# A change to a kernel

A Trainium2 kernel in raw Bass. Each change is traced through the code before it is run; then its result is given, and at the end why.

## The inputs

From the reference program:

~~~python
D_MODEL = 1024
BATCH = 1
SEQ = 1024
DEPTH = 2
DEC_BATCH = 8
DEC_SEQ = 8
PAST_LEN = 1024
PAGE_SIZE = 128
N_A_LAYERS = DEPTH // 2
N_B_LAYERS = DEPTH - N_A_LAYERS
N_HEADS = 16
HEAD_DIM = D_MODEL // N_HEADS
CONV_WIDTH = 3
D_FF = -(-8 * D_MODEL // (3 * 256)) * 256
PLE_DIM = 256
Q_BLOCK = 128
EPS = 1e-6
FORGET_BIAS_INIT = 3.0
kernel_name = "yoco_shortconv_forgetting_attn_step"
_drawn_inputs = setup_inputs
def setup_inputs(seed: int = 0) -> dict:
    key = jax.random.key(seed)
    ks = jax.random.split(key, 28)
    n_pages = PAST_LEN // PAGE_SIZE
    n_used = DEC_BATCH * n_pages
    n_pool = n_used + n_used // 4
    def nrm(k, shape, scale):
        return jax.random.normal(k, shape, jnp.float32) * scale
    return {
        'x_prompt': nrm(ks[0], (BATCH, SEQ, D_MODEL), 1.0),
        'x_sample': nrm(ks[1], (DEC_BATCH, DEC_SEQ, D_MODEL), 1.0),
        'state_conv': nrm(ks[2], (N_A_LAYERS, DEC_BATCH, CONV_WIDTH - 1, D_MODEL), 1.0),
        'cache_k': nrm(ks[3], (n_pool, PAGE_SIZE, N_HEADS, HEAD_DIM), 1.0),
        'cache_v': nrm(ks[4], (n_pool, PAGE_SIZE, N_HEADS, HEAD_DIM), 1.0),
        'cache_logf': jax.nn.log_sigmoid(FORGET_BIAS_INIT + nrm(ks[5], (n_pool, PAGE_SIZE, N_HEADS), 1.0)),
        'page_table': jax.random.permutation(ks[6], n_pool)[:n_used].reshape(DEC_BATCH, n_pages).astype(jnp.int32),
        'p_prompt': nrm(ks[7], (DEPTH, BATCH, SEQ, PLE_DIM), 1.0),
        'p_sample': nrm(ks[8], (DEPTH, DEC_BATCH, DEC_SEQ, PLE_DIM), 1.0),
        'norm_g': 1.0 + nrm(ks[9], (DEPTH, 4, D_MODEL), 0.02),
        'w_in': nrm(ks[10], (N_A_LAYERS, D_MODEL, 3 * D_MODEL), D_MODEL ** -0.5),
        'w_conv': nrm(ks[11], (N_A_LAYERS, CONV_WIDTH, D_MODEL), CONV_WIDTH ** -0.5),
        'w_out': nrm(ks[12], (N_A_LAYERS, D_MODEL, D_MODEL), D_MODEL ** -0.5),
        'g_kv': 1.0 + nrm(ks[13], (D_MODEL,), 0.02),
        'w_k': nrm(ks[14], (D_MODEL, D_MODEL), D_MODEL ** -0.5),
        'w_v': nrm(ks[15], (D_MODEL, D_MODEL), D_MODEL ** -0.5),
        'w_f': nrm(ks[16], (D_MODEL, N_HEADS), D_MODEL ** -0.5),
        'b_f': FORGET_BIAS_INIT + nrm(ks[17], (N_HEADS,), 0.1),
        'w_q': nrm(ks[18], (N_B_LAYERS, D_MODEL, D_MODEL), D_MODEL ** -0.5),
        'w_o': nrm(ks[19], (N_B_LAYERS, D_MODEL, D_MODEL), D_MODEL ** -0.5),
        'w_gate': nrm(ks[20], (DEPTH, D_MODEL, D_FF), D_MODEL ** -0.5),
        'w_up': nrm(ks[21], (DEPTH, D_MODEL, D_FF), D_MODEL ** -0.5),
        'w_down': nrm(ks[22], (DEPTH, D_FF, D_MODEL), D_FF ** -0.5),
        'w_ple': nrm(ks[23], (DEPTH, PLE_DIM, D_MODEL), PLE_DIM ** -0.5),
        'w_ple_gate': nrm(ks[24], (DEPTH, D_MODEL, D_MODEL), D_MODEL ** -0.5),
    }
def setup_inputs(seed=0):
    import zlib
    import numpy as np
    out = dict(_drawn_inputs(seed))
    spreads = {}
    factors = {'g_kv': 2.74}
    for name, (base, spread) in spreads.items():
        noise = np.random.default_rng([zlib.crc32(name.encode()), seed]).standard_normal(out[name].shape)
        drawn = base * np.exp(spread * noise) if base else spread * noise
        out[name] = __import__('jax').numpy.asarray(drawn.astype(out[name].dtype))
    for name, factor in factors.items():
        out[name] = (out[name] * factor).astype(out[name].dtype)
    return out
~~~

## The kernel

This version passes the check below. Parts that the changes do not touch are left out, as marked.

~~~python
from contextlib import ExitStack
import concourse.bass as bass
from concourse import mybir
F32 = mybir.dt.float32
F32R = mybir.dt.float32r
I32 = mybir.dt.int32
ALU = mybir.AluOpType
ACT = mybir.ActivationFunctionType
AX_X = mybir.AxisListType.X
ds = bass.ds
P = 128
D = 1024
C = D // P
SEQ = 1024
NB, NQ = 8, 8
NS = NB * NQ
T = SEQ + NS
# ... lines 18 to 25 left out
NT = len(TILES)
# ... lines 27 to 31 left out
SLAB0, BLK0 = {}, {}
_s = _b = 0
for _name, _ns, _nb in STAGES:
    SLAB0[_name], BLK0[_name] = _s, _b
# ... lines 36 to 41 left out
POST = [("post", 0), ("post", 1), ("post", 2)]
STEP0 = {"n_in": 0, "n_ffn0": 3, "n_kv": 6, "n_ffn1": 9}
XS0 = {"in": 0, "ffn0": 3, "pg0": 6, "kvq": 9, "o": 12, "ffn1": 15, "pg1": 18}
# ... lines 45 to 51 left out
A_H, A_XH, A_XL, A_Y, A_G = (B0 + i * REG for i in range(5))
# ... lines 53 to 57 left out
def trunk(nc, ins, outs):
# ... lines 59 to 68 left out
    xs_hi = sb("xs_hi", [P, C, T], F32R, A_XH)
    xs_lo = sb("xs_lo", [P, C, T], F32R, A_XL)
# ... lines 71 to 98 left out
    pT_hi = sb("pT_hi", [P, 2, T], F32R, A_G)
    pT_lo = sb("pT_lo", [P, 2, T], F32R, A_G + 8704)
    wp_hi = sb("wp_hi", [P, 2, 1024], F32R, A_G + 17408)
# ... lines 102 to 179 left out
    with ExitStack() as ctx:
        psum = ctx.enter_context(nc.psum_tensor("psum", [P, 8, 512], F32))
        def sem(name):
            return ctx.enter_context(nc.semaphore(name))
        def acc(b, t):
            return psum[:, 3 * (b % 2) + t, 0:TILES[t][1]]
# ... lines 186 to 189 left out
        acc_ready = sem("acc_ready")
# ... lines 191 to 202 left out
        h_ready = sem("h_ready")
        xs_hi_ready, xs_ready = sem("xs_hi_ready"), sem("xs_ready")
# ... lines 205 to 299 left out
        def _(sp):
# ... lines 301 to 350 left out
            sp.wait_ge(acc_ready, NT * (BLK0["v"] + 8))
# ... lines 352 to 357 left out
            for g in range(H):
# ... lines 359 to 363 left out
                if g == 2:
                    sp.wait_ge(acc_free, ACCS + NT * (BLK0["v"] + 8))
# ... lines 366 to 388 left out
        def _(pool):
# ... lines 390 to 436 left out
            def ffn(layer):
                pool.wait_ge(h_dve, 6 * layer + 6)
                pool.memset(y[:, :, :], 0.0).then_inc(y_zero, 1)
                pool.wait_ge(acc_ready, NT * (BLK0[f"pp{layer}"] - C))
# ... lines 441 to 453 left out
            pool.wait_ge(acc_free, ACCS + NT * (BLK0["k"] + 8))
# ... lines 455 to 468 left out
            pool.wait_ge(acc_ready, NT * (BLK0["v"] + 8))
            def load_head(g):
# ... lines 471 to 475 left out
                for half in range(2):
                    part = slice(DH * half, DH * half + DH)
# ... lines 478 to 556 left out
        def _(act_e):
# ... lines 558 to 573 left out
            def hi_run(n, count, gain=None):
                for j in range(n, n + count):
                    hi(j, gain)
            def block_squares(name, src, m, done, count):
                act_e.wait_ge(done, count)
# ... lines 579 to 583 left out
            def norm(name, seq, xs0, raw_split=False):
                s0, pending = STEP0[name], None
                for k, (kind, t) in enumerate(seq):
                    s = s0 + k
                    t0, n = TILES[t]
                    if kind == "post" or name == "n_kv":
                        act_e.wait_ge(post_sum, 3 * PQ[name] + t + 1)
                    else:
                        if name in HR0:
                            act_e.wait_ge(h_ready, HR0[name] + t + 1)
                        for j in range(4):
                            q = SQ0[name] + 4 * t + j
                            act_e.wait_ge(sq_used, q + 1)
                            A(sqp[q % 2][:, :, 0:n], h[:, 2 * j:2 * j + 2, t0:t0 + n], ACT.Square)\
                                .then_inc(sq_ready, 1)
                        act_e.wait_ge(sq_used, 2 + SQ0[name] + 4 * t + 4)
                    A(psum[:, 6 + s % 2, 0:n], psum[:, 6 + s % 2, 0:n], ACT.Sqrt, bias=eps_c[:, :], scale=1.0 / D)\
                        .then_inc(std_ready, 1)
                    if pending is not None:
                        pending()
                        pending = None
                    if kind == "pre":
                        def pending(s=s, t=t, t0=t0, n=n):
                            act_e.wait_ge(rb_used, s + 1)
                            A(xs_hi[:, :, t0:t0 + n], xn[t % 2][:, :, 0:n], ACT.Copy).then_inc(xs_hi_ready, 1)
                    elif raw_split:
                        def pending(t=t, t0=t0, n=n):
                            act_e.wait_ge(h_ready, HR0[name] + t + 1)
                            A(xs_hi[:, :, t0:t0 + n], h[:, :, t0:t0 + n], ACT.Copy).then_inc(xs_hi_ready, 1)
                if pending is not None:
                    pending()
            def joint(name, y_, squares, post_row, pre_row, ffn_slab):
                b, n0, b0 = JOINT[name], SLAB0[name], BLK0[name]
                def take(m, t):
                    t0, n = TILES[t]
                    act_e.wait_ge(acc_ready, ready(b0 + m, t))
# ... lines 620 to 622 left out
                    A(dst[:, t0:t0 + n], acc(b0 + m, t), ACT.Square).then_inc(tile_squared, 1)
                    A(y_[:, m, t0:t0 + n], acc(b0 + m, t), ACT.Copy, scale=vecT[:, m, post_row:post_row + 1])\
                        .then_inc(acc_free, 1)
                def high(t, half):
                    t0, n = TILES[t]
                    act_e.wait_ge(h_dve, 6 * b + 2 * t + half + 1)
                    for c in range(4 * half, 4 * half + 4):
                        ins = A(xs_hi[:, c, t0:t0 + n], h[:, c, t0:t0 + n], ACT.Copy,
# ... lines 631 to 697 left out
            norm("n_in", PRE, XS0["in"])
# ... lines 699 to 711 left out
            def ffn(layer):
                name = f"ffn{layer}"
                n0, b0 = SLAB0[name], BLK0[name]
# ... lines 715 to 733 left out
                def down(n, i=None, squares=False):
# ... lines 735 to 737 left out
                    else:
                        for m in range(C):
                            block_squares(f"n_ffn{layer}", y, m, acc_free, ACCS + NT * (b0 + 124 + m + 1))
# ... lines 741 to 748 left out
            def ple(layer):
                for tb, (t0, n) in enumerate(TOKB):
                    q = layer * NTB + tb
                    act_e.wait_ge(p_tr, q + 1)
                    A(pT_hi[:, :, t0:t0 + n], psum[:, tb % 6, 0:2 * P].rearrange("p (c t) -> p c t", c=2)[:, :, 0:n],
                      ACT.Copy).then_inc(p_hi_ready, 1)
                for u in range(2):
                    n = SLAB0[f"pp{layer}"] + u
                    act_e.wait_ge(raw_landed[n % RAWS], 16 * (n // RAWS + 1))
                    A(wp_hi[:, u, :], raw[n % RAWS][:, :], ACT.Copy).then_inc(hi_ready, 1)
                hi_run(SLAB0[f"pg{layer}"], 1)
                norm(f"n_ffn{layer}", POST, XS0[f"pg{layer}"], raw_split=True)
                n0, b0 = SLAB0[f"pg{layer}"], BLK0[f"pg{layer}"]
                def split_hi(t):
                    t0, n = TILES[t]
                    act_e.wait_ge(ple_added, NT * (C - 1) + t + 1)
                    A(xs_hi[:, :, t0:t0 + n], h[:, :, t0:t0 + n], ACT.Copy).then_inc(xs_hi_ready, 1)
                for m in range(C):
# ... lines 767 to 769 left out
                    for t, (t0, n) in enumerate(TILES):
                        q = (layer * C + m) * NT + t
                        act_e.wait_ge(acc_ready, NT * (b0 + 2 * m + 1) + t + 1)
                        if q >= NT:
                            act_e.wait_ge(ple_added, q + 1 - NT)
                        A(act[:, t0:t0 + n], acc(b0 + 2 * m + 1, t), ACT.Sigmoid).then_inc(ple_sig, 1)
# ... lines 776 to 785 left out
            norm("n_kv", POST, XS0["kvq"])
# ... lines 787 to 807 left out
            act_e.wait_ge(acc_free, ACCS + NT * (BLK0["v"] + 8))
# ... lines 809 to 848 left out
            def page_half(pg, count):
                act_e.wait_ge(st_ready, count)
# ... lines 851 to 858 left out
            def sample_probT(b, count):
                act_e.wait_ge(spv_done, b * (NPG + 1) + NPG + 1)
                act_e.wait_ge(st_ready, count + 1)
                A(sprobT[:, 0:4, :], psum[:, 4, :].rearrange("p (c t) -> p c t", c=4), ACT.Copy).then_inc(st_act, 1)
                act_e.wait_ge(st_ready, count + 3)
# ... lines 864 to 869 left out
            def next_in(b, count):
                act_e.wait_ge(st_ready, count + 1)
# ... lines 872 to 874 left out
                for pg in range(4):
                    page_half(pg, count + (3 + 2 * pg))
# ... lines 877 to 900 left out
            for t, (t0, n) in enumerate(TILES):
                A(xs_hi[:, :, t0:t0 + n], qo[:, :, t0:t0 + n], ACT.Copy).then_inc(xs_hi_ready, 1)
# ... lines 903 to 909 left out
        def _(dve):
# ... lines 911 to 913 left out
            def lo(n, gain=None, i=None, per=0):
# ... lines 915 to 919 left out
                else:
                    for c in range(C):
                        k = slice(c * P, (c + 1) * P)
# ... lines 923 to 925 left out
            def lo_run(n, count, gain=None):
                for j in range(n, n + count):
                    lo(j, gain)
            def tile_ready(blk, t, last=False, two=False, second=0):
                dve.wait_ge(acc_ready, ready(blk, t, two, second))
                if last:
                    dve.sem_inc(slab_used, 1)
            def norm(name, seq, ysrc, post_row, pre_row, xs0, raw_split=False):
                s0, pending = STEP0[name], None
                for k, (kind, t) in enumerate(seq):
                    s = s0 + k
                    t0, n = TILES[t]
                    rb = psum[:, 6 + s % 2, 0:n]
                    dve.wait_ge(std_ready, s + 1)
                    V.reciprocal(rb, rb).then_inc(rb_ready, 1)
                    if kind == "pre" and t == 2:
                        dve.wait_ge(xs_ready, xs0 + 1)
                    dve.wait_ge(rb_ready, s + 1)
                    for c in range(C):
                        if kind == "post":
                            ins = V.scalar_tensor_tensor(ysrc[:, c, t0:t0 + n], ysrc[:, c, t0:t0 + n],
                                                         vecT[:, c, post_row:post_row + 1], rb, ALU.mult, ALU.mult)
                        elif pre_row is not None:
                            ins = V.scalar_tensor_tensor(xn[t % 2][:, c, 0:n], h[:, c, t0:t0 + n],
                                                         vecT[:, c, pre_row:pre_row + 1], rb, ALU.mult, ALU.mult)
                        else:
                            ins = V.tensor_tensor(xn[t % 2][:, c, 0:n], h[:, c, t0:t0 + n], rb, ALU.mult)
                    ins.then_inc(rb_used, 1)
                    if kind == "post":
                        dve.wait_ge(rb_used, s + 1)
                        V.tensor_tensor(h[:, :, t0:t0 + n], h[:, :, t0:t0 + n], ysrc[:, :, t0:t0 + n], ALU.add)\
                            .then_inc(h_ready, 1)
                    if pending is not None:
                        pending()
                        pending = None
                    if kind == "pre" or raw_split:
                        src = xn[t % 2][:, :, 0:n] if kind == "pre" else h[:, :, t0:t0 + n]
                        def pending(t=t, t0=t0, n=n, src=src):
                            dve.wait_ge(xs_hi_ready, xs0 + t + 1)
                            V.tensor_tensor(xs_lo[:, :, t0:t0 + n], src, xs_hi[:, :, t0:t0 + n].bitcast(F32),
                                            ALU.subtract).then_inc(xs_ready, 1)
                if pending is not None:
                    pending()
# ... lines 969 to 997 left out
            norm("n_in", PRE, None, None, ROW_G + 0, XS0["in"])
            V.memset(cup[:, 0:2], 0.0).then_inc(conv_step, 1)
            with dve.Fori(0, C // 2) as i:
                for u in range(2):
# ... lines 1002 to 1013 left out
                    for part, dst in enumerate((bgate, zconv)):
                        lo(3 * u + part + 1, None, i, 6)
                        for t, (t0, n) in enumerate(TILES):
                            tile_ready(blk + part, t, t == NT - 1)
                            copy(f(dst[:, mm, t0:t0 + n]), acc(3 * u + part, t)).then_inc(acc_free, 1)
# ... lines 1019 to 1021 left out
                    for t, (t0, n) in enumerate(TILES):
                        tile_ready(blk + 2, t, t == NT - 1)
                        np_ = min(t0 + n, SEQ) - t0
                        ins = V.tensor_tensor(cup[:, 2 + t0:2 + t0 + np_], f(zconv[:, mm, t0:t0 + np_]),
                                              acc(3 * u + 2, t)[:, 0:np_], ALU.mult)
                        if np_ < n:
                            step(ins)
                            ins = V.tensor_tensor(cup_s[:, :, 2:], f(zconv[:, mm, SEQ:T]).rearrange("p (b t) -> p b t", b=NB),
                                                  acc(3 * u + 2, t)[:, np_:n].rearrange("p (b t) -> p b t", b=NB), ALU.mult)
# ... lines 1031 to 1059 left out
            def plain(name, dst, gain_next, scale=None, gain=None, squares=None, after=None, skip=0,
                      scale_of=None):
                n0, b0 = SLAB0[name], BLK0[name]
                for m in range(C):
# ... lines 1064 to 1069 left out
                    for t, (t0, n) in enumerate(TILES):
# ... lines 1071 to 1073 left out
                        if scale is None:
                            V.tensor_copy(dst[:, m, t0:t0 + n], acc(b0 + m, t)).then_inc(acc_free, 1)
                        else:
                            V.scalar_tensor_tensor(dst[:, m, t0:t0 + n], acc(b0 + m, t), scale, rbB[:, t0:t0 + n],
# ... lines 1078 to 1088 left out
            def joint(name, y_, squares, pre_row, xs0):
                b, n0, b0 = JOINT[name], SLAB0[name], BLK0[name]
# ... lines 1091 to 1097 left out
                def scaled(t, half):
                    t0, n = TILES[t]
                    k = slice(4 * half, 4 * half + 4)
# ... lines 1101 to 1104 left out
                def added(t, half):
                    t0, n = TILES[t]
                    k = slice(4 * half, 4 * half + 4)
                    dve.wait_ge(y_scaled, 6 * b + 2 * t + half + 1)
                    V.tensor_tensor(h[:, k, t0:t0 + n], h[:, k, t0:t0 + n], y_[:, k, t0:t0 + n], ALU.add).then_inc(h_dve, 1)
                def low(t):
                    t0, n = TILES[t]
                    dve.wait_ge(xs_hi_ready, xs0 + t + 1)
                    for c in range(C):
                        ins = V.scalar_tensor_tensor(xs_lo[:, c, t0:t0 + n], h[:, c, t0:t0 + n],
                                                     vecT[:, c, pre_row:pre_row + 1],
                                                     xs_hi[:, c, t0:t0 + n].bitcast(F32), ALU.mult, ALU.subtract)
# ... lines 1117 to 1146 left out
            joint("out", y_mix, psq, ROW_G + 2, XS0["ffn0"])
            def ffn(layer):
                name = f"ffn{layer}"
                n0, b0, c0 = SLAB0[name], BLK0[name], layer * 22
                def gate_up(slab, blk, chunk, par, i=None, first=False):
                    for j in range(2):
                        two = first and j == 0
                        if not first:
                            lo(slab + 2 * j + 1, None, i, 12)
                        for t, (t0, n) in enumerate(TILES):
                            if two:
                                if t == 1:
                                    tile_ready(blk, 2, True, True)
                                    lo(slab + 2)
# ... lines 1161 to 1164 left out
                            V.tensor_tensor(act[:, t0:t0 + n], acc(2 * j, t), rbB[:, t0:t0 + n], ALU.mult)\
# ... lines 1166 to 1176 left out
                        if two:
                            lo(slab + 3)
                        else:
                            lo(slab + 2 * j + 2, None, i, 12)
                        dve.wait_ge(acc_free, blk * NT + (ACCS + (2 * j + 1) * NT))
                        for t in range(NT + 1):
                            if t < NT:
# ... lines 1184 to 1186 left out
                                V.tensor_tensor(act[:, t0:t0 + n], act[:, t0:t0 + n], acc(2 * j + 1, t), ALU.mult)\
# ... lines 1188 to 1196 left out
                def down(slab, blk, i=None, squares=None):
                    for s in range(2):
                        if s == 0:
                            lo(slab + 1, None, i, 12)
                        elif not squares:
                            lo(slab + 2, None, i, 12)
                        if s == 0:
                            dve.wait_ge(acc_free, blk * NT + ACCS)
                        for m in range(4):
                            for t, (t0, n) in enumerate(TILES):
                                tile_ready(blk + 4 * s + m, t, m == 3 and t == NT - 1)
                                yy = y[:, 4 * s + m, t0:t0 + n]
                                V.tensor_tensor(yy, yy, acc(m, t), ALU.add).then_inc(acc_free, 1)
# ... lines 1210 to 1220 left out
                down(n0 + 64, b0 + 124, None, f"n_ffn{layer}")
            def ple(layer):
                for tb, (t0, n) in enumerate(TOKB):
                    dve.wait_ge(p_hi_ready, layer * NTB + tb + 1)
                    V.tensor_tensor(pT_lo[:, :, t0:t0 + n],
                                    psum[:, tb % 6, 0:2 * P].rearrange("p (c t) -> p c t", c=2)[:, :, 0:n],
                                    pT_hi[:, :, t0:t0 + n].bitcast(F32), ALU.subtract).then_inc(p_ready, 1)
                for u in range(2):
                    n = SLAB0[f"pp{layer}"] + u
                    dve.wait_ge(hi_ready, n + 1)
                    V.tensor_tensor(wp_lo[:, u, :], raw[n % RAWS][:, :], wp_hi[:, u, :].bitcast(F32), ALU.subtract)\
# ... lines 1232 to 1235 left out
                dve.wait_ge(acc_free, ACCS + NT * BLK0[f"pg{layer}"])
                norm(f"n_ffn{layer}", POST, y, ROW_G + 4 * layer + 3, None, XS0[f"pg{layer}"], raw_split=True)
                n0, b0 = SLAB0[f"pg{layer}"], BLK0[f"pg{layer}"]
                def split_lo(t):
                    t0, n = TILES[t]
                    dve.wait_ge(ple_added, NT * (C - 1) + t + 1)
                    dve.wait_ge(xs_hi_ready, XS0["kvq"] + t + 1)
                    V.tensor_tensor(xs_lo[:, :, t0:t0 + n], h[:, :, t0:t0 + n], xs_hi[:, :, t0:t0 + n].bitcast(F32),
                                    ALU.subtract).then_inc(xs_ready, 1)
                for m in range(C):
                    if n0 + m + 1 < SLABS:
                        lo_run(n0 + m + 1, 1, ROW_KV if n0 + m + 1 == SLAB0["k"] else None)
                    for t, (t0, n) in enumerate(TILES):
# ... lines 1249 to 1252 left out
                        V.tensor_tensor(act[:, t0:t0 + n], act[:, t0:t0 + n], acc(b0 + 2 * m, t), ALU.mult)\
# ... lines 1254 to 1364 left out
            def page_half(pg, count):
                dve.wait_ge(st_ready, count)
# ... lines 1367 to 1384 left out
                V.tensor_tensor(sstat[:, 5:6], sstat[:, 3:4], sstat[:, 4:5], ALU.add).then_inc(sp_step, 1)
                dve.wait_ge(sp_step, b * 4 + 3)
                V.reciprocal(sstat[:, 6:7], sstat[:, 5:6]).then_inc(sp_step, 1)
            def sample_out(b, count):
                dve.wait_ge(spv_done, b * (NPG + 1) + NPG + 1)
                dve.wait_ge(st_ready, count + 2)
                V.tensor_copy(sprobT[:, 4:8, :], psum[:, 5, :].rearrange("p (c t) -> p c t", c=4)).then_inc(st_dve, 1)
                dve.wait_ge(spv_done, b * (NPG + 1) + 2 * (NPG + 1))
                V.tensor_scalar(o_rows[:, :], psum[:, 7, 0:2 * P], sstat[:, 6:7], None, ALU.mult).then_inc(so_rows, 1)
            def out_back(b):
                dve.wait_ge(so_tr, b + 1)
                cols = ds(b * NQ + SEQ, NQ)
                for i in range(2):
                    copy(qo_pairs(DH, P, i, cols), po_pairs(DH, P, i)).then_inc(so_taken, 1)
            def next_in(b, par, count, act_count, dve_count):
                dve.wait_ge(st_ready, count + 2)
                if not (isinstance(b, int) and b == 0):
                    dve.wait_ge(cum_ready, b)
                V.tensor_copy(lf_pageT[:, 512:1024], psum[0:H, 5, :]).then_inc(st_dve, 1)
                for pg in range(4):
                    page_half(pg, count + (4 + 2 * pg))
                    if pg == 0:
                        dve.wait_ge(st_act, act_count + 2)
                        dve.wait_ge(st_dve, dve_count + 2)
                        V.tensor_tensor_scan(cum[:, :], one16[:, :].broadcast_to([H, NK]), lf_pageT[:, :], 0.0,
                                             ALU.mult, ALU.add).then_inc(cum_ready, 1)
                    elif pg == 1:
                        dve.wait_ge(cum_ready, b + 1)
                        V.tensor_scalar(cum_new[par][:, :], fsum_new[:, :], cum[:, NK - 1:NK], None, ALU.add)\
                            .then_inc(fb_ready, 1)
                    if pg == 0 and not (isinstance(b, int) and b < 2):
                        out_back(b - 2)
            def sequence(b, par, first, last):
                n0 = st_before(b)[0]
                for pg in range(4, 8):
                    page_half(pg, n0 + (2 * (pg - 4) + 2))
                    if pg == 4 and not first:
                        sample_max(b - 1, 1 - par)
                    elif pg == 6 and not first:
                        row_sums(b - 1)
                if not last:
                    queries(b + 1, 1 - par)
                if not first:
                    sample_out(b - 1, n0 + 8)
                if not last:
                    next_in(b + 1, 1 - par, *st_mid(b, first))
            dve.wait_ge(qbd_zero, 2)
            queries(0, 0)
            next_in(0, 0, 3, 2, 1)
            sequence(0, 0, True, False)
            with dve.Fori(0, NB // 2 - 1) as i:
                sequence(i * 2 + 1, 1, False, False)
                sequence(i * 2 + 2, 0, False, False)
            sequence(NB - 1, 1, False, True)
            out_back(NB - 2)
            sample_max(NB - 1, 1)
            row_sums(NB - 1)
            sample_out(NB - 1, 21 * NB)
            lo_run(SLAB0["o"], 1)
            out_back(NB - 1)
            for t, (t0, n) in enumerate(TILES):
                dve.wait_ge(xs_hi_ready, XS0["o"] + t + 1)
                if t == 0:
                    dve.wait_ge(so_taken, 4 * NB)
                V.tensor_tensor(xs_lo[:, :, t0:t0 + n], qo[:, :, t0:t0 + n], xs_hi[:, :, t0:t0 + n].bitcast(F32),
                                ALU.subtract).then_inc(xs_ready, 1)
            joint("o", y, psq_att, ROW_G + 6, XS0["ffn1"])
            ffn(1)
            ple(1)
            dve.wait_ge(ple_added, 2 * C * NT)
            for tb in range(NTB):
                row(TR_Y, tb)
        @block.tensor
        def _(pe):
            M = nc.tensor.matmul
            def three(out, wh, wl, xh, xl, first, last):
                M(out, wh, xh, start=first, stop=False)
                M(out, wh, xl, start=False, stop=False)
                return M(out, wl, xh, start=False, stop=last)
            def slab(n, i=None, per=0):
# ... lines 1465 to 1471 stand in the diff
                    for c in range(C):
# ... lines 1473 to 1478 stand in the diff
                        wh, _ = weights(sl, slice(c * P, (c + 1) * P))
                        ins = M(out, wh, xl[:, c, t0:t0 + n], start=False, stop=c == C - 1)
                    ins.then_inc(acc_ready, 1)
            def block8(blk, par, sl, xh, xl, xs0=None, after_tile=None):
                for t, (t0, n) in enumerate(TILES):
                    pe.wait_ge(acc_free, blk * NT + (t + 1))
                    if xs0 is not None:
                        tile_in_parts([(acc(par, t), sl)], xh, xl, xs0, t)
                    else:
                        for c in range(C):
                            wh, wl = weights(sl, slice(c * P, (c + 1) * P))
                            ins = three(acc(par, t), wh, wl, xh[:, c, t0:t0 + n], xl[:, c, t0:t0 + n],
                                        c == 0, c == C - 1)
                        ins.then_inc(acc_ready, 1)
                    if after_tile:
                        after_tile(par, t)
            def transposes_in(tr0, src_of):
                for tb, (t0, n) in enumerate(TOKB):
                    g = tr0 + tb
                    if g >= 3:
                        pe.wait_ge(tr_act, g - 2)
                        pe.wait_ge(tr_dve, g - 2)
                    for half in range(2):
                        for c in range(4):
                            ins = src_of(tb, t0, n, half, c, 2 * (g % 3) + half)
                        ins.then_inc(tr_ready, 1)
            def norm(name, seq, take=None):
                all_ones = ones[:, 0:1].broadcast_to([P, P])
                for k, (kind, t) in enumerate(seq):
                    if take is not None and k not in take:
                        continue
                    s = STEP0[name] + k
                    t0, n = TILES[t]
                    if s >= 2:
                        pe.wait_ge(rb_used, s - 1)
                    out = psum[:, 6 + s % 2, 0:n]
                    if kind == "post" or name == "n_kv":
                        pe.wait_ge(psq_added, 7 * PQ[name] + 7)
                        M(out, all_ones, SSUM[name][:, t0:t0 + n], start=True, stop=True).then_inc(post_sum, 1)
                        continue
                    for j in range(4):
                        q = SQ0[name] + 4 * t + j
                        pe.wait_ge(sq_ready, q + 1)
                        M(out, all_ones, sqp[q % 2][:, 0, 0:n], start=j == 0, stop=False)
                        M(out, all_ones, sqp[q % 2][:, 1, 0:n], start=False, stop=j == 3).then_inc(sq_used, 1)
            pe.sem_inc(sq_used, 2)
            pe.wait_ge(consts, 4)
            def x_in(tb, t0, n, half, c, bank):
                src = x_nat[:, tb, :] if tb < 8 else xs_nat[:, :]
                if half == 0 and c == 0:
                    pe.wait_ge(x_landed[tb], 16)
                f0 = (4 * half + c) * P
                return nc.tensor.transpose(psum[:, bank, c * P:c * P + n], src[:, f0:f0 + P], ident[0:n, 0:n])
            transposes_in(TR_X, x_in)
            pe.wait_ge(vec_landed, 64)
            for c in range(C):
                ins = nc.tensor.transpose(psum[:, 6, c * NVEC:(c + 1) * NVEC], vec_nat[:, c * P:(c + 1) * P],
                                          ident[0:NVEC, 0:NVEC])
            ins.then_inc(vec_tr, 1)
            pe.wait_ge(vec_done, 1)
            pe.wait_ge(tr_act, NTB)
            pe.wait_ge(tr_dve, NTB)
            norm("n_in", PRE)
            with pe.Fori(0, C // 2) as i:
                for u in range(6):
                    slab(u, i, 6)
                    block8(i * 6 + u, u, u, xs_hi, xs_lo, XS0["in"])
            def plain(name, xh, xl, xs0=None, after=None, start=0, stop=C, after_tile=None):
                for m in range(start, stop):
                    slab(SLAB0[name] + m)
                    block8(BLK0[name] + m, m, SLAB0[name] + m, xh, xl, xs0, after_tile)
                    if after:
                        after(m)
            slab(SLAB0["out"])
            pe.wait_ge(mix_ready, C - 1)
            for t, (t0, n) in enumerate(TILES):
                pe.wait_ge(acc_free, BLK0["out"] * NT + (t + 1))
                for c in range(C - 1):
                    wh, wl = weights(SLAB0["out"], slice(c * P, (c + 1) * P))
                    three(acc(0, t), wh, wl, mix_hi[:, c, t0:t0 + n], mix_lo[:, c, t0:t0 + n],
                          c == 0, False)
            pe.wait_ge(mix_ready, C)
            for t, (t0, n) in enumerate(TILES):
                wh, wl = weights(SLAB0["out"], slice((C - 1) * P, C * P))
                three(acc(0, t), wh, wl, mix_hi[:, C - 1, t0:t0 + n], mix_lo[:, C - 1, t0:t0 + n],
                      False, True).then_inc(acc_ready, 1)
# ... lines 1565 to 1569 left out
            def token_sums(q, src):
# ... lines 1571 to 1573 left out
                for j, off in enumerate(tok_blocks(t)):
                    c = tok_col(q, j)
                    ins = M(psum[:, 6, c:c + 1], src[:, off:off + P], ones[:, 0:1], start=True, stop=True)
# ... lines 1577 to 1583 left out
            def token_rows(q):
# ... lines 1585 to 1590 left out
                for j, off in enumerate(tok_blocks(q % NT)):
                    c = tok_col(q, j)
                    ins = M(psum[:, 7, off:off + P], tok_inv[:, c:c + 1].broadcast_to([P, P]), ident[:, :],
                            start=True, stop=True)
                ins.then_inc(row_ready, 1)
            def last_block(name, xh, xl):
                b, blk, n = JOINT[name], BLK0[name] + 7, SLAB0[name] + 7
                slab(n)
                for t, (t0, nn) in enumerate(TILES):
                    pe.wait_ge(acc_free, blk * NT + t + 1)
                    for c in range(C):
# ... lines 1602 to 1605 left out
                        wh, wl = weights(n, slice(c * P, (c + 1) * P))
                        ins = three(acc(blk, t), wh, wl, xh[:, c, t0:t0 + nn], xl[:, c, t0:t0 + nn], c == 0, c == C - 1)
                    ins.then_inc(acc_ready, 1)
            def first_pair(layer):
                name = f"ffn{layer}"
                n, blk, xs0, q = SLAB0[name], BLK0[name], XS0[name], 6 * layer
                def high(u, t, half):
                    t0, nn = TILES[t]
                    for c in range(4 * half, 4 * half + 4):
                        wh, wl = weights(n + u, slice(c * P, (c + 1) * P))
                        M(acc(blk + u, t), wh, xs_hi[:, c, t0:t0 + nn], start=c == 0, stop=False)
                        M(acc(blk + u, t), wl, xs_hi[:, c, t0:t0 + nn], start=False, stop=False)
                def low(u, t):
                    t0, nn = TILES[t]
                    for c in range(C):
                        wh, _ = weights(n + u, slice(c * P, (c + 1) * P))
                        ins = M(acc(blk + u, t), wh, xs_lo[:, c, t0:t0 + nn], start=False, stop=c == C - 1)
                    ins.then_inc(acc_ready, 1)
                slab(n)
                for t in range(NT):
                    pe.wait_ge(acc_free, blk * NT + t + 1)
                    pe.wait_ge(xs_half, NT * layer + t + 1)
                    high(0, t, 0)
                    if t == 0:
                        token_rows(q + 1)
                        post_sums(layer, 2)
                    pe.wait_ge(xs_hi_ready, xs0 + t + 1)
                    high(0, t, 1)
                    if t == 0:
                        token_rows(q + 2)
                        slab(n + 1)
                    elif t == 2:
                        token_rows(q + 3)
                        pe.wait_ge(xs_ready, xs0 + t + 1)
                        low(0, t)
                    pe.wait_ge(acc_free, (blk + 1) * NT + t + 1)
                    high(1, t, 0)
                    high(1, t, 1)
                    if t == 2:
                        pre_sums(layer, 1)
                    else:
                        pe.wait_ge(xs_ready, xs0 + t + 1)
                        low(0, t)
                    low(1, t)
                    if t == 1:
                        pre_sums(layer, 0)
                token_rows(q + 4)
            plain("out", mix_hi, mix_lo, start=1, stop=C - 1)
            pe.wait_ge(conv_rows_done, 2)
            last_block("out", mix_hi, mix_lo)
            def ffn(layer):
                name = f"ffn{layer}"
                n0, b0, c0 = SLAB0[name], BLK0[name], layer * 22
                def last_row(par, t):
                    if t == 0:
                        pre_sums(layer, 2)
                        token_rows(6 * layer + 5)
                def gate_up(n, blk, i=None, first=False):
                    if first:
                        first_pair(layer)
                    for u in range(2 if first else 0, 4):
                        slab(n + u, i, 12)
                        block8(blk + u, u, n + u, xs_hi, xs_lo, None, last_row if first and u == 2 else None)
                def down(n, blk, chunks, par, i=None):
                    pe.wait_ge(hid_ready, chunks * NT + NT)
                    for s in range(2):
                        slab(n + s, i, 12)
                        for m in range(4):
                            for t, (t0, nn) in enumerate(TILES):
                                pe.wait_ge(acc_free, blk * NT + ((4 * s + m) * NT + t + 1))
                                for c in range(2):
                                    wh, wl = weights(n + s, slice(c * 512 + m * P, c * 512 + (m + 1) * P))
                                    ins = three(acc(m, t), wh, wl, hid_hi[par][:, c, t0:t0 + nn], hid_lo[par][:, c, t0:t0 + nn],
                                                c == 0, c == 1)
                                ins.then_inc(acc_ready, 1)
                gate_up(n0, b0, None, True)
                with pe.Fori(0, 5) as i:
                    gate_up(n0 + 4, i * 24 + (b0 + 4), i)
                    down(n0 + 8, i * 24 + (b0 + 8), i * 4 + (c0 + 2), 0, i)
                    gate_up(n0 + 10, i * 24 + (b0 + 16), i)
                    down(n0 + 14, i * 24 + (b0 + 20), i * 4 + (c0 + 4), 1, i)
                down(n0 + 64, b0 + 124, c0 + 22, 0)
            def ple(layer):
                pe.wait_ge(p_landed, 16 * NTB * (layer + 1))
                pe.wait_ge(acc_free, ACCS + NT * BLK0[f"pg{layer}"])
                for tb, (t0, n) in enumerate(TOKB):
                    if tb >= 6:
                        pe.wait_ge(p_ready, layer * NTB + tb - 5)
                    for c in range(2):
# ... lines 1695 to 1702 stand in the diff
                    for t, (t0, n) in enumerate(TILES):
                        pe.wait_ge(acc_free, NT * b0 + (ACCS if m == 0 else 6 * m + 2 * t + 2))
                        for c in range(2):
                            k = slice(c * 512 + (m % 4) * P, c * 512 + (m % 4 + 1) * P)
                            ins = three(acc(0, t), wp_hi[:, m // 4, k], wp_lo[:, m // 4, k],
                                        pT_hi[:, c, t0:t0 + n], pT_lo[:, c, t0:t0 + n], c == 0, c == 1)
                        ins.then_inc(acc_ready, 1)
# ... lines 1710 to 1716 stand in the diff
                            ins = three(acc(1, t), wh, wl, xs_hi[:, c, t0:t0 + n], xs_lo[:, c, t0:t0 + n], c == 0, c == C - 1)
                        ins.then_inc(acc_ready, 1)
            ffn(0)
            ple(0)
            def kv_squares(m, t):
                if m == 0 and t == 2:
                    norm("n_kv", POST, (0, 1))
                elif m == 1 and t == 1:
                    norm("n_kv", POST, (2,))
            plain("k", xs_hi, xs_lo, XS0["kvq"], after_tile=kv_squares)
            pe.wait_ge(wf_lo_s, 1)
            pe.wait_ge(rb_used, STEP0["n_kv"] + NT)
            for t, (t0, n) in enumerate(TILES):
                if t == 2:
                    pe.wait_ge(f_z, 1)
                for c in range(C):
                    ins = three(psum[0:H, 6 + t % 2, 0:n], wf_hi[:, c, :], wf_lo[:, c, :],
                                xs_hi[:, c, t0:t0 + n], xs_lo[:, c, t0:t0 + n], c == 0, c == C - 1)
                ins.then_inc(f_acc, 1)
            def out_of(src):
                def go(tb, t0, n, half, c, bank):
                    return nc.tensor.transpose(psum[0:n, bank, c * P:(c + 1) * P], src[:, 4 * half + c, t0:t0 + n],
                                               ident[:, :])
                return go
            def key_row(tb):
                g, (t0, n) = TR_K + tb, TOKB[tb]
                if tb == 0:
                    pe.wait_ge(f_step, 1)
                    for b in range(NTB):
                        b0 = min(b * P, T - P)
                        ins = nc.tensor.transpose(psum[:, 6, b * H:(b + 1) * H], flog[:, b0:b0 + P], ident[0:H, 0:H])
                    ins.then_inc(f_tr, 1)
                    pe.wait_ge(f_step, 2)
                pe.wait_ge(tr_act, g)
                pe.wait_ge(tr_dve, g)
                for half in range(2):
                    for c in range(4):
                        ins = out_of(y)(tb, t0, n, half, c, 6 + half)
                    ins.then_inc(tr_ready, 1)
            pe.wait_ge(acc_free, ACCS + NT * (BLK0["k"] + 8))
            plain("q", xs_hi, xs_lo, after=key_row)
            key_row(8)
            def forget_rows(m):
                if m == 3:
                    pe.wait_ge(f_step, 6)
                    nc.tensor.transpose(psum[0:H, 6, 0:P], lf[:, 8, :], ident[:, :]).then_inc(f_tr, 1)
                if m:
                    return
                pe.wait_ge(tr_act, TR_V)
                pe.wait_ge(tr_dve, TR_V)
                for tb in range(8):
                    ins = nc.tensor.transpose(psum[0:H, 6 + tb // 4, (tb % 4) * P:(tb % 4 + 1) * P], lf[:, tb, :],
                                              ident[:, :])
                    if tb % 4 == 3:
                        ins.then_inc(f_tr, 1)
            plain("v", xs_hi, xs_lo, after=forget_rows)
            pe.wait_ge(acc_free, ACCS + NT * (BLK0["v"] + 8))
            transposes_in(TR_V, out_of(vT))
            pe.wait_ge(tr_act, TR_Y)
            pe.wait_ge(tr_dve, TR_Y)
            pe.wait_ge(mask_ready, 2)
            pe.wait_ge(f_step, 8)
            def scores(i):
                g, qb = i // NI, QBS[i % NI]
                hh, b = g % 2, S_AT[i % NI]
                if i % NI == 0:
                    pe.wait_ge(aug_landed[hh], 32 * (g // 2 + 1))
                    pe.wait_ge(low_split, 2 * g + 2)
                if i >= S_BACK[i % NI]:
                    pe.wait_ge(exp_done, i - S_BACK[i % NI] + 1)
                qs = slice(qb * P, (qb + 1) * P)
                for part in range((qb + 4) // 4):
                    k0 = 512 * part
                    k1 = min(k0 + 512, (qb + 1) * P)
                    diag = k1 == (qb + 1) * P
                    out = psum[:, b + part, 0:k1 - k0]
                    M(out, q_hl[hh][:, qs], k_hh[hh][:, k0:k1], start=True, stop=False)
                    M(out, q_high[hh][:, qs], k_low[hh][:, k0:k1], start=False, stop=not diag)
                    if diag:
                        M(psum[:, b + part, k1 - k0 - P:k1 - k0], ident_r[:, :], causal_r[:, :], start=False,
# ... lines 1797 to 1808 left out
            def outputs(p):
# ... lines 1810 to 1816 left out
                for c in range(qb[0] + 1):
                    for u in range(2):
                        if c <= qb[u]:
                            ins = M(o_view(u, qb[u]), v_keys[:, c, DH * head:DH * head + DH], probT[(2 * p + u) % 4][:, c, :],
                                    start=c == 0, stop=c == qb[u])
                ins.then_inc(pv_done, 1)
            def spread(g):
                pe.wait_ge(rinv_s, g + 1)
                pe.wait_ge(pt_act, HEADG // 2 * (g + 1) + (1 if g < H - 1 else 0))
                for k in range(0, NI, 2):
                    for u in range(2):
                        qb = QBS[k + u]
                        ins = M(psum[DH * u:DH * u + DH, 5, P * (qb // 2):P * (qb // 2) + P],
# ... lines 1830 to 1867 left out
            def rows4(j):
                return slice(QW * j, QW * j + QW)
            def pair_scores(par, out, keys, first, last):
                for i in range(2):
                    for j in range(4):
                        ins = M(out(j), qdiag[par][:, 2 * j + i, :], keys(2 * j + i), start=first and i == 0,
                                stop=last and i == 1)
                return ins
            def forget_terms(out, of, first, last):
                for j in range(4):
                    ins = M(out(j), nexpand[:, rows4(j)], of, start=first, stop=last)
# ... lines 1879 to 1890 left out
            def sample_pv(b, na, nv):
                pe.wait_ge(st_act, na + 3)
                pe.wait_ge(st_dve, nv + 2)
                for pg in range(NPG):
                    pe.wait_ge(vpage_landed[pg], b * 16 + 16)
                    for j in range(4):
                        ins = M(psum[rows4(j), 7, 0:2 * P], sprobT[:, pg, rows4(j)],
                                v_page[:, pg, 2 * P * j:2 * P * (j + 1)], start=pg == 0, stop=False)
                    ins.then_inc(spv_done, 1)
                for j in range(4):
                    ins = M(psum[rows4(j), 7, 0:2 * P], sprobT[0:NS, 8, rows4(j)],
# ... lines 1902 to 1909 left out
            def sequence(b, par, first, last):
                _, na, nv = st_before(b)
# ... lines 1912 to 1928 left out
                _, ma, mv = st_mid(b, first)
# ... lines 1930 to 1947 left out
                M(psum[:, 6, 0:NS], qsel[:, :], wmask[:, ds(b * (-NQ) + 56, NS)], start=False, stop=True)\
# ... lines 1949 to 1957 left out
            _, na, nv = st_mid(NB - 1, False)
# ... lines 1959 to 1961 left out
            plain("o", xs_hi, xs_lo, XS0["o"], stop=C - 1)
            last_block("o", xs_hi, xs_lo)
# ... lines 1964 to 1989 left out
~~~

## The check

Each version is built for the chip and then run in the instruction-level simulator with its race detector on. The run must end, and the outputs must be finite and agree with the reference within bounds. A version can fail by a data race, a semaphore race, a deadlock, NaN or inf, wrong values, a read of memory that it has not written, or a refusal by the build. The simulator fills memory that was never written with NaN and refuses most reads of bytes that still belong to an earlier tile. The race detector takes semaphore waits and drains, with what follows from them, as order. Queue order serves between TensorE's matmuls and transposes, except in the row-tile case below; on another engine it does not order a compute instruction's write after an earlier compute instruction's read, whatever the distance. It also counts as data races, when nothing orders them, two engines on one PSUM bank and 32-partition quadrant, reads included; two matmuls from different row tiles of one tiling mode into one bank and quadrant; and two Pool instructions in which different Q7 cores both read or both write the same 16 partitions, the cores being counted from each operand's start partition. A wait on an engine's compute instruction covers its earlier compute instructions. Most reads of SBUF or PSUM bytes last written under another tensor's name are refused, padding included.

## Change 1, to the kernel above

~~~diff
--- before.py
+++ after.py
@@ -1465,7 +1465,11 @@
                 pe.wait_ge(lo_ready, n + 1 if i is None else i * per + (n + 1))
             def weights(n, k):
                 return w_hi[n % HLS][:, k], w_lo[n % RAWS][:, k]
-            def tile_in_parts(blocks, xh, xl, xs0, t):
+            def keep_busy(count, sl):
+                for j in range(count):
+                    wh, _ = weights(sl, slice((j % C) * P, (j % C + 1) * P))
+                    M(psum[:, 5, 0:384], wh, xs_hi[:, j % C, 0:384], start=True, stop=True)
+            def tile_in_parts(blocks, xh, xl, xs0, t, idle=0):
                 t0, n = TILES[t]
                 pe.wait_ge(xs_hi_ready, xs0 + t + 1)
                 for out, sl in blocks:
@@ -1473,6 +1477,7 @@
                         wh, wl = weights(sl, slice(c * P, (c + 1) * P))
                         M(out, wh, xh[:, c, t0:t0 + n], start=c == 0, stop=False)
                         M(out, wl, xh[:, c, t0:t0 + n], start=False, stop=False)
+                keep_busy(idle, blocks[0][1])
                 pe.wait_ge(xs_ready, xs0 + t + 1)
                 for out, sl in blocks:
                     for c in range(C):
@@ -1695,8 +1700,12 @@
                         ins = nc.tensor.transpose(psum[:, tb % 6, c * P:c * P + n], p_nat[0:n, tb, c * P:(c + 1) * P],
                                                   ident[0:n, 0:n])
                     ins.then_inc(p_tr, 1)
-                norm(f"n_ffn{layer}", POST)
+                norm(f"n_ffn{layer}", POST, (0, 1))
+                slab(SLAB0[f"pg{layer}"])
+                pe.wait_ge(acc_ready, NT * BLK0[f"pg{layer}"])
                 pe.wait_ge(p_ready, (layer + 1) * NTB)
+                keep_busy(50, SLAB0[f"pg{layer}"])
+                norm(f"n_ffn{layer}", POST, (2,))
                 slab(SLAB0[f"pp{layer}"] + 1)
                 n0, b0 = SLAB0[f"pg{layer}"], BLK0[f"pg{layer}"]
                 for m in range(C):
@@ -1710,7 +1719,7 @@
                     slab(n0 + m)
                     for t, (t0, n) in enumerate(TILES):
                         if m == 0:
-                            tile_in_parts([(acc(1, t), n0)], xs_hi, xs_lo, XS0[f"pg{layer}"], t)
+                            tile_in_parts([(acc(1, t), n0)], xs_hi, xs_lo, XS0[f"pg{layer}"], t, (42, 32, 0)[t])
                             continue
                         for c in range(C):
                             wh, wl = weights(n0 + m, slice(c * P, (c + 1) * P))
~~~

### Trace

1. The diff, hunk by hunk.
 - Hunk 1: new `keep_busy(count, sl)`. It issues `count` matmuls into `psum[:, 5, 0:384]` (bank 5, all quadrants, `start=True, stop=True`), with stationary `w_hi[sl % HLS]` and moving `xs_hi[:, j % C, 0:384]`. There is no increment and no wait. `tile_in_parts` gains `idle=0`.
 - Hunk 2: `keep_busy(idle, blocks[0][1])` between the high products and `pe.wait_ge(xs_ready, xs0 + t + 1)`.
 - Hunk 3: in `ple`, the norm on TensorE is split into takes (0, 1) and (2,). Between them stand `slab` of pg, a wait on `acc_ready`, the existing `p_ready` wait and `keep_busy(50, ...)`.
 - Hunk 4: the m == 0 call of `tile_in_parts` passes idle 42, 32, 0 for t = 0, 1, 2.

2. Hunk 1, legality. Can `psum[:, 5, 0:384]` be a matmul output? 384 fp32 values are 1536 bytes, inside one 2 KiB bank. The stationary is 128 columns of `w_hi`, the same slice form that `three` uses. The moving operand is F32R `xs_hi`, 384 columns from one c, with K = 128. All of these match existing operand kinds, so legality closes. For callers with the default idle, `range(0)` issues nothing, so `n_in`, `k` and `o` are unchanged.

3. Bank 5 at `keep_busy(50)`. Who used it last? `acc(b, t)` is bank `3 * (b % 2) + t`, so bank 5 is `acc(odd, 2)`. FFN use of it ends at `pe.wait_ge(acc_free, ACCS + NT * BLK0[f"pg{layer}"])`, which stands before the p transposes. The transposes use `tb % 6`, so tb = 5 writes bank 5. ACT reads it into `pT_hi`. DVE waits for `p_hi_ready`, reads it for `pT_lo` and increments `p_ready`. The retained `pe.wait_ge(p_ready, (layer + 1) * NTB)` covers all NTB blocks and stands before `keep_busy(50)`. Bank 5 is free there, and the norm uses banks 6 and 7 only.

4. Bank 5 in hunks 2 and 4. At m = 0, t = 0 the real group is open in bank 3 (`acc(1, 0)`), and at t = 1 it is open in bank 4. The filler's `start=True` clears bits in bank 5 alone; the Trainium skill's PSUM page gives the cleared region as the one bank on the written quadrants. So the open groups in banks 3 and 4 survive. At t = 2, idle is 0 and the real group opens bank 5 with `start=c == 0`, overwriting the filler. Matmuls on TensorE complete in program order, so the overwrite lands later. The first consumer of bank 5 waits for `acc_ready` of t = 2. PSUM closes.

5. Counts and deadlock in hunk 3. Does the new `pe.wait_ge(acc_ready, NT * BLK0[...pg])` ask for something not yet issued? The pg block's first consumer waits on ACT for `NT * (b0 + 2 * m + 1) + t + 1`, so NT * b0 counts every group before pg. Those groups were issued earlier, and the `acc_free` wait already needed their results. It is met. The pg slab: ACT does `hi_run(SLAB0[f"pg{layer}"], 1)` before its norm. DVE's printed loop starts at `n0 + m + 1`, so the low part of n0 is not made in that loop. The place where it is made lies in left-out lines; the printed DVE code from its norm up to that loop makes none. The old order also needed it before m = 0. No cycle is shown by the printed lines. For the norm, takes (0, 1) give `post_sum` counts for t = 0 and 1. Take (2,) needs `rb_used >= s - 1`, met by the t = 0 step, which needs only the first sum. No deadlock.

6. The weight operand. `weights(sl, ...)` reads `w_hi[n % HLS]` after `slab` of that slab. Its release happens when DVE consumes pg block tiles, and those come later in PE order than the filler. It closes.

7. The moving operand at `keep_busy(50)`: `xs_hi[:, j % C, 0:384]`. Who writes these bytes around this time? ACT runs `norm(f"n_ffn{layer}", POST, XS0[f"pg{layer}"], raw_split=True)`. By hand:
 - k = 0, t = 0: wait `post_sum` for t = 0, Sqrt, then define pending for tile 0.
 - k = 1, t = 1: wait `post_sum` for t = 1, Sqrt, then `pending()`. That does `act_e.wait_ge(h_ready, HR0[name] + t + 1)` with t = 0, then `A(xs_hi[:, :, t0:t0 + n], h[:, :, t0:t0 + n], ACT.Copy).then_inc(xs_hi_ready, 1)`, writing all c of tile 0, from column 0.
 Whatever the exact width of `TILES[0]`, it begins where the filler's read begins, so both touch every chunk c in the first columns.

8. Does anything hold the ACT copy until after the filler? The copy needs `post_sum` for t = 0 and 1. Both come from `norm(..., (0, 1))`, which PE issues before the filler. It also needs `h_ready` for tile 0. DVE gives that after the reciprocal, eight `scalar_tensor_tensor` on tile 0 and the add, which need only `std_ready` of s0. The third sum, issued after the filler, gates only k = 2. So no wait on the ACT chain covers a filler matmul; the filler carries no increment, and the first later PE increment is the third `post_sum`.

9. Does anything hold the filler until after the ACT copy? PE's waits between take (0, 1) and the filler are `slab` (weight splits), `acc_ready` (PE's own count) and `p_ready`. DVE issues its `p_ready` increments before its `norm`, and ACT does `p_hi_ready` and the pg high split before its own norm. None is raised after the `xs_hi` copy. PE first waits for `xs_hi_ready` at `XS0[pg] + 1` inside `tile_in_parts` at m = 0, well after the filler. So the read of `xs_hi` tile 0 by TensorE and its rewrite by ScalarE are unordered both ways. The values go to a discarded bank, but the accesses still conflict in SBUF. The engines are separate processors that only semaphores order, as the Trainium skill's architecture page states.

10. Could a weight split wait in `slab(SLAB0[pg])` imply that order after all? For this slab `lo_ready` is raised by DVE. For it to cover ACT's tile-0 copy, DVE would have to make that low part after waiting for `xs_hi_ready`, inside or after its norm. The printed DVE norm does no weight split, and the loop after it starts at n0 + 1. So no such order arises.

11. The other fillers, at m = 0. At t = 0 and 1 they read columns 0:384 after `pe.wait_ge(xs_hi_ready, xs0 + t + 1)`, so tile 0's copy is done if `TILES[0]` spans 384 columns (its definition is left out). The next rewrite, `split_hi`, waits for `ple_added` of the last m, which follows later matmuls. These close, subject to that width.

12. Weighing. PSUM, counts and numerical results hold. The conflict of steps 7 to 9 is present on every schedule as a missing order, and occurs first in `ple(0)`: the 50 filler reads of `xs_hi` against ACT's tile-0 copy. The forecast is a data race on `xs_hi`.

Verdict before the run: it fails with a data race (chance of passing: 4 in 100).

### Result

The version failed with a data race.

~~~text
RaceCondition: Single-core race (core 0)
WRITE(xs_hi_50) without proper synchronization with prior op READ(xs_hi_50) which is PE instruction #7273, but this WRITE is only synchronized with PE instructions through #7224.
Prior Instruction I-12821 :  PE Matmult out=[dt.float32@psum_set+2560:[[4096, 128], [1, 384]]] in=[dt.float32r@xs_hi_50_set:[[8704, 128], [1, 384]], dt.float32r@w_hi0_59_set:[[1024, 128], [1, 128]]] start_tensor_calc=True stop_tensor_calc=True tile_size=(128, 128) tile_position=(0, 0) 
Current Instruction I-3121 : ACT Activation wait:S[h_ready]>=1 out=[dt.float32r@xs_hi_50_set:[[8704, 128], [1088, 8], [1, 384]]] in=[dt.float32@h_49_set:[[8704, 128], [1088, 8], [1, 384]], 0, 1, 0] func=ActivationFunctionType.Copy  update:S[xs_hi_ready]++1
~~~

## Trying a fix

Steps 7 to 9 found it. READ #7273 is a filler with `start=True`, bank 5 at +2560, and PE is covered only through #7224; the 384-column WRITE waiting for `h_ready` >= 1 is ACT's tile-0 copy. The moving operand must be stable here: `pT_hi` is, after `p_ready`.

~~~diff
--- before.py
+++ after.py
@@ -1469,5 +1469,5 @@
                 for j in range(count):
                     wh, _ = weights(sl, slice((j % C) * P, (j % C + 1) * P))
-                    M(psum[:, 5, 0:384], wh, xs_hi[:, j % C, 0:384], start=True, stop=True)
+                    M(psum[:, 5, 0:384], wh, pT_hi[:, j % 2, 0:384], start=True, stop=True)
             def tile_in_parts(blocks, xh, xl, xs0, t, idle=0):
                 t0, n = TILES[t]
~~~

All fillers now read `pT_hi`, whose blocks are complete behind the `p_ready` wait and which the real products of `ple` read until m = 7. Its next writer must already wait for those later TensorE reads. Dtype and width match, and no count, bank or group moves. The remaining risk is a second fault hidden by the first, in `slab` or the left-out releases of that region; it looks small. Chance of passing: 90 in 100.

The patched version passed the check.

The run confirms that with `pT_hi` as the moving operand the program passes; it was not run on a chip. The patch cures the fault: no filler reads `xs_hi` any more, and no wait was added. All filler counts, the split norm and the early `slab` stay, so the change gives up nothing. That other users of `pT_hi`'s memory wait long enough was a guess at left-out lines, which the check bears out.

## Why change 1 failed

The deciding rule is the message's own: a write needs an order after an earlier read on another engine. Before the change, the reads of `xs_hi` by the feed-forward products came before the post sums on TensorE, so ScalarE's wait for a sum covered them, and `tile_in_parts` reads the new tile only after `xs_hi_ready`. The 50 fillers before the third sum stood outside both; those inside `tile_in_parts` come after `xs_hi_ready`.

By the code a chip's result would not suffer: the filler only reads `xs_hi`, and its bank 5 output is overwritten by the real group's `start=c == 0` before any consumer. Only the checker objects.

The trace in hindsight. The forecast was right, by the reported pair. Steps 7 to 9 decided it, and they hold. Steps 5 and 6 rested on left-out lines: where the low part of the first pg slab is made, and when its weights are released. The patched version keeps that early slab and passes. Step 10 did not rest on them: the diff prints the whole body of `slab`, which is the `lo_ready` wait alone, and the printed DVE norm and the loop after it make no low part of the first pg slab. Step 11 left the width of `TILES[0]` open, and the message settles it as 384.

To carry over. When a matmul is added, even one whose result is discarded, check that each write by another engine to the bytes it reads is ordered before or after it. Either the matmul comes behind a wait that covers the write, or the write comes behind a wait that covers the matmul. A matmul without an increment is covered only through a later TensorE instruction, not by an increment issued before it.
